# A change to a kernel

A Trainium2 kernel in Tile. Each change is traced through the code before it is run; then its result is given, and at the end why.

## The inputs

From the reference program:

~~~python
D_MODEL = 1024
BATCH = 1
SEQ = 512
DEPTH = 2
DEC_BATCH = 8
DEC_SEQ = 8
PAST_LEN = 256
PAGE_SIZE = 128
BRANCH_WIDTH = D_MODEL // 2
N_BRANCH = 3
S5_WIDTH = BRANCH_WIDTH
S5_GROUP = 16
S5_GROUPS = S5_WIDTH // S5_GROUP
S5_STATE = 64
FOX_HEAD_DIM = 64
FOX_HEADS = BRANCH_WIDTH // FOX_HEAD_DIM
FOX_WIDTH = FOX_HEADS * FOX_HEAD_DIM
Q_BLOCK = 128
SSD_WIDTH = BRANCH_WIDTH
SSD_HEAD_DIM = 64
SSD_HEADS = SSD_WIDTH // SSD_HEAD_DIM
SSD_GROUPS = 2
SSD_STATE = 128
SSD_CONV = 4
SSD_CHUNK = 128
SSD_CONV_DIM = SSD_WIDTH + 2 * SSD_GROUPS * SSD_STATE
D_IN = N_BRANCH * D_MODEL + S5_WIDTH + 3 * FOX_WIDTH + FOX_HEADS + SSD_WIDTH + SSD_CONV_DIM + SSD_HEADS
D_FF = ((8 * D_MODEL // 3 + 127) // 128) * 128
N_EXPERTS = 8
TOP_K = 2
D_FF_EXPERT = D_MODEL
N_DENSE = (DEPTH + 1) // 2
N_MOE = DEPTH // 2
ALPHA = (2 * DEPTH) ** 0.25
BETA = (8 * DEPTH) ** -0.25
LN_EPS = 1e-5
RMS_EPS = 1e-5
kernel_name = 'hybrid_s5_fox_ssd_decoder_step'
~~~

## The kernel

This version passes the check below. Parts that the changes do not touch are left out, as marked.

~~~python
import math
from contextlib import ExitStack, nullcontext
import concourse.bass as bass
import concourse.tile as tile
from concourse import mybir
from concourse._compat import with_exitstack
F32 = mybir.dt.float32
F32R = mybir.dt.float32r
I32 = mybir.dt.int32
U32 = mybir.dt.uint32
AF = mybir.ActivationFunctionType
OP = mybir.AluOpType
AX = mybir.AxisListType
ET = mybir.EngineType
PSUM = bass.MemoryType.PSUM
DRAM = bass.MemoryType.DRAM
P = 128
D = 1024
NP_ = 512
NB, NS = 8, 8
T = NP_ + NB * NS
HF = T // 2
KT = D // P
# ... lines 24 to 26 left out
C_GATE, C_U, C_Q, C_K, C_V, C_FG, C_Z, C_XBC, C_DT = 0, 3072, 3584, 4096, 4608, 5120, 5128, 5640, 6664
DFF = 2816
NE, FE = 8, 1024
CAP = 176
# ... lines 31 to 43 stand in the diff
    act, dve, pool, pe, sp = nc.scalar, nc.vector, nc.gpsimd, nc.tensor, nc.sync
    consts = ctx.enter_context(tc.tile_pool(name="consts", bufs=1))
    wk = ctx.enter_context(tc.tile_pool(name="wk", bufs=2))
    ps = ctx.enter_context(tc.tile_pool(name="ps", bufs=1, space=PSUM))
    dr = ctx.enter_context(tc.tile_pool(name="dr", bufs=1, space=DRAM))
    xx = ctx.enter_context(ExitStack())
# ... lines 50 to 56 stand in the diff
        return U("A", shape, dt, name)
    def SW(name="s"):
        return U("S", [P, 512], F32, name)
    def phase(name, **bufs):
        st_ = ExitStack()
        cur["pool"] = st_.enter_context(tc.tile_pool(name=name, bufs=1, reuse_waits="tile"))
        cur["bufs"] = bufs
        return st_
    def W5(name="w"):
        return U("W", [P, 512], F32, name)
    def V5(name="v"):
        return wk.tile([P, 512], F32, name=name, tag="v5", bufs=4)
    def MM(n=HF, name="mm"):
        return ps.tile([P, 512], F32, name=name, tag="mm", bufs=2)
    def PX(name="px"):
        return ps.tile([P, 512], F32, name=name, tag="px", bufs=2)
    def PA(name="pa"):
        return ps.tile([P, 512], F32, name=name, tag="pa", bufs=1)
    def PF(name="pf"):
        return ps.tile([P, 512], F32, name=name, tag="pf", bufs=2)
    def P5(name="p5"):
        return ps.tile([P, 512], F32, name=name, tag="p5", bufs=1)
    def cp(out, in_):
        return act.activation(out, in_, AF.Copy)
    def mul(e, out, a, b):
        return e.tensor_tensor(out, a, b, op=OP.mult)
# ... lines 83 to 86 left out
    def stt(out, a, s, b, op0, op1):
        dve.scalar_tensor_tensor(out, a, s, b, op0=op0, op1=op1)
# ... lines 89 to 96 left out
    def bc(ap, axis, n):
        u = ap.unsqueeze(axis)
        shp = list(u.shape)
        shp[axis] = n
        return u.to_broadcast(shp)
    def dexp(out, x, n):
        ki_ = wk.tile([P, 80], I32, name="eki", bufs=1)
        f = wk.tile([P, 3, 80], F32, name="ef", bufs=1)
# ... lines 105 to 133 left out
    pidx = consts.tile([P, 1], I32, name="pidx")
    pool.iota(pidx, pattern=[[0, 1]], base=0, channel_multiplier=1)
    pb_i = consts.tile([P, 1], I32, name="pb_i")
    dve.tensor_scalar(pb_i, pidx, 3, None, op0=OP.arith_shift_right)
# ... lines 138 to 182 left out
    dve.tensor_scalar(me_i, pidx, 4, 1, op0=OP.arith_shift_right, op1=OP.bitwise_and)
# ... lines 184 to 193 left out
    sp.dma_start(out=pgt, in_=pt_flat.unsqueeze(0).to_broadcast([P, 16]))
    pgi = []
# ... lines 196 to 198 left out
        dve.tensor_tensor(t, t, pidx.to_broadcast([P, 16]), op=OP.add)
# ... lines 200 to 209 left out
        sp.dma_start(out=xt[:n], in_=src)
    def x_tr(i):
        n = P if i < 4 else 64
        xt = xts[i]
        for k0 in (0, 4):
            pt = (PX, PF)[k0 // 4]("xp")
            pv = pt.rearrange("p (k t) -> p k t", k=4)
            for k in range(4):
                tr(pv[:, k, :n], xt[:n, (k0 + k) * P:(k0 + k + 1) * P], n)
            s = slice(i * P, i * P + n)
            split(xh[:, k0:k0 + 4, s], xl[:, k0:k0 + 4, s], pv[:, :, :n])
# ... lines 221 to 223 left out
    def wload(src, c0, ncol, kt, after=None):
# ... lines 225 to 231 left out
        if after is not None:
            tc.add_manual_dep(i_.ins, after.ins.name, mybir.DependencyInfo(
                mybir.DependencyClass.Sync, mybir.DependencyReason.DATA), reason="gather first")
        return raw
    def wsplit(raw, ncol, kt, e=None):
        w = []
        for a in range(0, kt, 4):
            n = min(4, kt - a)
# ... lines 240 to 245 left out
            if e is None:
# ... lines 247 to 250 left out
            w.append((hi, lo))
        return w
    def mm3(outs, w, kt, x, sls, st=True, sp_=True, m=P):
        for o, s in zip(outs, sls):
            for k in range(kt):
                wh_, wl_ = w[k // 4]
# ... lines 257 to 263 stand in the diff
        for hs in (((0,), (1,)) if by_half else ((0, 1),)):
            for j in range(ncol // P):
                w = wsplit(first.pop(0) if first else wload(src, c0 + j * P, P, kt), P, kt)
                o = [MM()[:, :HF] for h in hs]
                mm3(o, w, kt, x, [HS[h] for h in hs])
# ... lines 269 to 271 left out
    KZ = [dr.tile([4, P, 256], F32, name=f"KZ{l}") for l in range(2)]
    KD = [dr.tile([4, P, 2, 512], F32, name=f"KD{l}") for l in range(2)]
    QD = [dr.tile([4, P, 2, 512], F32, name=f"QD{l}") for l in range(2)]
    VD = [dr.tile([4, P, 512], F32, name=f"VD{l}") for l in range(2)]
    XD = [dr.tile([8, P, T], F32, name=f"XD{l}") for l in range(2)]
    FD = [dr.tile([4, P, T], F32, name=f"FD{l}") for l in range(2)]
    YS = [dr.tile([4, P, T], F32, name=f"YS{l}") for l in range(2)]
    MD = [dr.tile([8, P, T], F32, name=f"MD{l}") for l in range(2)]
    GD = [dr.tile([24, P, T], F32, name=f"GD{l}") for l in range(2)]
    ZD = [dr.tile([4, P, T], F32, name=f"ZD{l}") for l in range(2)]
    CD = [dr.tile([P, 2, 16, 144], F32, name=f"CD{l}") for l in range(2)]
    BD = [dr.tile([P, 16, 2, P], F32, name=f"BD{l}") for l in range(2)]
    UD = [dr.tile([512, 576], F32, name=f"UD{l}") for l in range(2)]
    YD = [dr.tile([512, 576], F32, name=f"YD{l}") for l in range(2)]
    CTD = [dr.tile([8, 512], F32, name=f"CTD{l}") for l in range(2)]
    a8 = [consts.tile([P, 2, 8, 16], F32, name=f"a8{l}") for l in range(2)]
    def cmul(e, orr, oi, ar, ai, br_, bi, t):
        mul(e, orr, ar, br_)
        mul(e, t, ai, bi)
        sub(e, orr, orr, t)
# ... lines 292 to 298 stand in the diff
        for i, nm in enumerate(("s5_lam_re", "s5_lam_im")):
            sp.dma_start(out=lam[:, i, :].rearrange("p (a n) -> p a n", a=2),
                         in_=A[nm][l].rearrange("(a g) n -> g a n", a=2))
        ldt = wk.tile([P, 16], F32, name="ldt", bufs=1)
        for a in range(2):
            sp.dma_start(out=ldt[a * 64:(a + 1) * 64],
                         in_=A["s5_log_dt"][l, a * 16:(a + 1) * 16].unsqueeze(0).to_broadcast([64, 16]))
        dq = wk.tile([P, 4], F32, name="dq", bufs=1)
        dl = lamt[:4, 256:384]
# ... lines 308 to 320 stand in the diff
        bb = s5b[:, 0:512].rearrange("p (i g c) -> p i g c", i=2, g=16)
        cc = s5b[:, 512:1024].rearrange("p (i g c) -> p i g c", i=2, g=16)
        lr, li, dt, th, mag, kf, r, rc, wv, sn, cs, ar, ai, nr, den, qr, qi, t1 = [sm[:, i] for i in range(18)]
# ... lines 324 to 330 left out
        ki = wk.tile([P, 16], I32, name="ki", bufs=1)
# ... lines 332 to 337 left out
        stt(r, kf, -c1, th, OP.mult, OP.add)
        stt(r, kf, -c2, r, OP.mult, OP.add)
        stt(r, kf, -c3, r, OP.mult, OP.add)
        lim = 3.1415925
        for src, off, dst in ((r, 0.0, sn), (r, math.pi / 2, cs)):
# ... lines 343 to 367 left out
        def powers(t, i1):
            tmp = wk.tile([P, 4, 16], F32, name="ptmp", bufs=1)
            for s, n in ((1, 1), (2, 2), (4, 4)):
                o = i1 + s
                m = lambda q: bc(t[:, q, i1 + s - 1, :], 1, n)
                v = lambda q: t[:, q, i1:i1 + n, :]
                cmul(e, t[:, 0, o:o + n, :], t[:, 1, o:o + n, :], m(0), m(1), v(0), v(1), tmp[:, :n])
# ... lines 375 to 390 stand in the diff
        cp(s5b[:, 512:1024], pt)
        bbd = []
        for i in range(2):
            t_ = V5("bbd").rearrange("p (g a c) -> p g a c", g=16, a=2)
            pool.memset(t_, 0.0)
# ... lines 396 to 408 stand in the diff
            mul(en, o0, cr, pr_)
            mul(en, t_, ci, pi_)
            sub(en, o0, o0, t_)
            mul(en, o1, cr, pi_)
            mul(en, t_, ci, pr_)
            stt(o1, o1, -1.0, t_, OP.mult, OP.subtract)
# ... lines 415 to 421 stand in the diff
                    tr(pt[:, g * P:(g + 1) * P], bm[:, i, g].rearrange("p s c -> p (s c)"), P)
                cp(bo[:, :, i, :], pt.rearrange("p (g c) -> p g c", g=4))
            pool.dma_start(out=BD[l][:, gs], in_=bo)
            pt = P5()
            for g in range(4):
                for i in range(2):
                    pe.matmul(pt[g * 32:(g + 1) * 32, 0:P], lhsT=bbd[i][:, q * 4 + g].rearrange("p a c -> p (a c)"),
                              rhs=ca[:, i, g, 0:8].rearrange("p t c -> p (t c)"), start=(i == 0), stop=(i == 1))
            kz = wk.tile([P, HF], F32, name="kz", tag="v288", bufs=4)
            pool.memset(kz[:, 0:P], 0.0)
# ... lines 432 to 437 stand in the diff
            for s in range(8):
                act.dma_start(out=uc[a][s * 16:(s + 1) * 16],
                              in_=UD[l].rearrange("(g c) (s k) -> s c g k", c=16, s=8)[7 - s, :, a * 16:(a + 1) * 16])
        V = [UA([P, 16, 73], name=f"V{i}") for i in range(2)]
        s5s = V5("s5s")
        s5f = V5("s5f")
        vs = [s5s[:, i * P:(i + 1) * P].rearrange("p (g b) -> p g b", g=16) for i in range(2)]
        h0 = [s5s[:, (2 + i) * P:(3 + i) * P] for i in range(2)]
        for i, nm in enumerate(("state_s5_re", "state_s5_im")):
            sh = wk.tile([P, HF], F32, name="sh", tag="v288", bufs=4)[:, 0:P]
            for a in range(2):
                act.dma_start(out=sh[:, a * 64:(a + 1) * 64],
                              in_=A[nm][l].rearrange("b (a g) n -> a b g n", a=2)[a])
# ... lines 451 to 455 left out
        for q in range(4):
            bm = UA([P, 4, 2, P], name="bmu")
            act.dma_start(out=bm, in_=BD[l][:, q * 4:q * 4 + 4])
            for i in range(2):
                pt = P5()
                pv = pt[:, :288].rearrange("p (g k) -> p g k", g=4)
# ... lines 462 to 495 left out
        for b in range(1, 8):
            C = [bc(V[i][:, :, 8 + b * 8], 2, 7) for i in range(2)]
# ... lines 498 to 531 left out
        for q in range(4):
# ... lines 533 to 540 left out
            for a in range(2):
                tu = tus[:, a:8:2]
                pt = P5()
                pv = pt[:, :288].rearrange("p (g k) -> p g k", g=4)
# ... lines 545 to 548 left out
                yv = yg[a][:, q * 4:q * 4 + 4, :]
# ... lines 550 to 598 left out
    def load_params(l):
        params_dma(l)
        params_tr(l)
    def params_dma(l):
        prow[l] = rows = V5("prow")[:104, 0:P]
        for nm, r0, n in (("b_gate", R_BG, 24), ("ln1_g", R_L1G, 8), ("ln1_b", R_L1B, 8), ("ln2_g", R_L2G, 8),
                          ("ln2_b", R_L2B, 8), ("ssd_conv_w", R_CW, 32), ("ssd_conv_b", R_CB, 8),
                          ("s5_b_glu", R_GLU, 4), ("ssd_norm_w", R_NW, 4)):
            s = A[nm][l]
            if len(s.shape) == 2:
                s = s.rearrange("a b -> (a b)")
            sp.dma_start(out=rows[r0:r0 + n], in_=s.rearrange("(r c) -> r c", c=P))
        for i, nm in enumerate(("b_fgate", "ssd_dt_bias", "ssd_a_log", "ssd_d")):
            sp.dma_start(out=tokp[l][:, i * 8:(i + 1) * 8], in_=A[nm][l].unsqueeze(0).to_broadcast([P, 8]))
    def params_tr(l):
        rows = prow[l]
        pt = PX()
        tr(pt[:, :104], rows, 104)
        cp(prm[l], pt[:, :104])
        dve.tensor_scalar(prm[l][:, R_BG:R_BG + 24], prm[l][:, R_BG:R_BG + 24], 0.5, None, op0=OP.mult)
        dve.tensor_scalar(prm[l][:, R_CW:R_CB + 8], prm[l][:, R_CW:R_CB + 8], 0.5, None, op0=OP.mult)
        dve.tensor_scalar(prm[l][:, R_NW:R_NW + 4], prm[l][:, R_NW:R_NW + 4], 0.5, None, op0=OP.mult)
# ... lines 621 to 627 stand in the diff
            if h == 0:
                us[j] = wk.tile([P, 8, 72], F32, name="us", tag="xp", bufs=4)
            ov = o.rearrange("p (k s) -> p s k", s=8)
            for a, b, k0 in (((0, 36, 8),), ((0, 28, 44), (28, 36, 0)))[h]:
                cp(us[j][:, :, k0:k0 + b - a], ov[:, :, a:b])
            if h == 1:
                i_ = pool.dma_start(out=UD[l][j * P:(j + 1) * P].rearrange("p (s k) -> p s k", s=8), in_=us[j])
                if j == 0:
                    S["late"] = i_
            for at, f in hooks:
                if (j, h) == at:
                    f()
        colblocks(A["w_in"][l], C_U, 512, 8, X, ev_u, by_half=True, first=first)
    def mixer(l):
        w_in = A["w_in"][l]
        raw = wload_fd(w_in)
        w = wsplit(raw, 16, 8)
        fd = wk.tile([16, T], F32, name="fd", tag="xp", bufs=4)
        o = [MM()[:16, :HF] for h in range(2)]
        mm3(o, w, 8, X, HS, m=16)
        for h in range(2):
            cp(fd[:, HS[h]], o[h])
        pt = PX()
        pv = pt[:, :80].rearrange("p (i c) -> p i c", c=16)
# ... lines 652 to 675 left out
        stt(ss[:, 2], ss[:, 2], 2.0, ss[:, 0], OP.mult, OP.mult)
        lf1 = lf.rearrange("p i a h -> p (i a h)")
        stt(lf1, lf1, 0.0, ss[:, 2], OP.max, OP.add)
# ... lines 679 to 681 left out
        S["lf"] = lf
        cs8 = wk.tile([P, 8, 24], F32, name="cs8", bufs=1)
        pt = PX()
        for j0 in (0, 4):
            cst = W5("cst")
            act.dma_start(out=cst[:24], in_=A["state_conv"][l].rearrange("b j c -> (b j) c")[:, j0 * P:j0 * P + 512])
            for j in range(4):
                tr(pt[:, (j0 + j) * 24:(j0 + j + 1) * 24], cst[:24, j * P:(j + 1) * P], 24)
        cp(cs8.rearrange("p a b -> p (a b)"), pt[:, :192])
# ... lines 691 to 700 stand in the diff
        fillers(l)
        y5 = s5_glu(l, *sg)
        yv = hilo(y5)
        fill_z(l, 4 - NZ[l], NZ[l])
        merge5(l, yv)
    def dense(src, c0, kt, x, hs=(0, 1)):
        w = wsplit(wload(src, c0, P, kt), P, kt)
        o = [MM()[:, :HF] for h in hs]
        mm3(o, w, kt, x, [HS[h] for h in hs])
        return o
    def kqv_fox(l, w_in):
        kS, qS = S["kS"], S["qS"] = [wk.tile([P, 4, 64], F32, name=n, bufs=1) for n in ("kS", "qS")]
        vn = S["vn"] = wk.tile([P, 512], F32, name="vn", bufs=1)
        pool.memset(vn[64:], 0.0)
        vS = wk.tile([P, HF], F32, name="vS", tag="h288", bufs=4)[:, 0:256].rearrange("p (j t) -> p j t", j=4)
        def tok(v, out, D_):
# ... lines 717 to 719 left out
            d = wk.tile([P, T], F32, name="tok", tag="xp", bufs=4)[:, 0:512]
# ... lines 721 to 724 left out
        def kqv(j):
            cs = slice(j * P, (j + 1) * P)
            ov = lambda oi: O[oi][l, 0].rearrange("(i p) h d -> p i (h d)", p=P)[:, :, cs]
            ts = []
# ... lines 729 to 754 left out
        pt = PF()
# ... lines 756 to 759 left out
        pt = PF()
# ... lines 761 to 814 left out
        for hp in range(4):
# ... lines 816 to 824 left out
            for h2 in range(2):
                for i in range(4):
                    pend.append(((hp, i, h2), front(hp, i, h2)))
                    if len(pend) > FLAG:
                        u_, r_ = pend.pop(0)
                        back(*u_, r_)
        for u_, r_ in pend:
            back(*u_, r_)
    def lag(units, front, back, n):
        pend = []
        for u in units:
            pend.append((u, front(*u)))
            if len(pend) > n:
                u_, r_ = pend.pop(0)
# ... lines 839 to 854 stand in the diff
                if l == 0:
                    pool.tensor_copy(lmv[64:, :, k, e], bc(ident[64:, 64:128].rearrange("p (s e q) -> p s e q", s=4, e=2)[:, :, e], 2, 2))
                pool.tensor_tensor(lmv[:64, :, k, e], l4[:, 2 * k:2 * k + 2].unsqueeze(1).unsqueeze(3).to_broadcast([64, 4, 2, 8]),
                                   bc(mq.rearrange("p (s e q) -> p s e q", s=4, e=2)[:, :, e], 2, 2), op=OP.mult)
        yt = U("ST", [P, 512], name="yfs")[:, 0:256].rearrange("p (k b q) -> p k b q", k=4, b=8)
        def front(bp):
# ... lines 861 to 865 left out
            for e in range(2):
                c0 = bp * 16 + e * 8
                dve.tensor_tensor(qbv[:, e, :, e], bc(qS[:, :, c0:c0 + 8], 2, 2),
                                  hm2.unsqueeze(1).unsqueeze(3).to_broadcast([P, 4, 2, 8]), op=OP.mult)
                for g in range(2):
                    dve.tensor_copy(lx[:, g, :, e],
                                    bc(lfp[:, bp * 4 + 2 * e + g].rearrange("p (k h) -> p k h", k=4), 3, 8))
            vpg = {}
            sc = PA()[:, :320]
# ... lines 875 to 956 left out
                xpt[j] = wk.tile([P, 603], F32, name="xp", tag="xp", bufs=4)
# ... lines 958 to 989 left out
    def ssd(l):
# ... lines 991 to 995 left out
        pt = PX()
# ... lines 997 to 1000 left out
        pt = PX()
# ... lines 1002 to 1014 left out
        def front(i):
            n = P if i < 4 else 64
            ts = slice(i * P, i * P + n)
# ... lines 1018 to 1056 left out
        def back(i, r_):
            XC, xdd, bt, yt = r_
            n = P if i < 4 else 64
            ts = slice(i * P, i * P + n)
# ... lines 1061 to 1133 left out
    def ssd_sample(l, adt, XC, xdd, bt, yo, h0s):
        adx = SW("adx")
        pool.tensor_copy(adx[:64].rearrange("p (h d) -> p h d", h=8), bc(adt[:64, 4, :], 2, 64))
        pt = PX()
# ... lines 1138 to 1142 left out
        for g in range(2):
# ... lines 1144 to 1154 left out
            for q in range(2):
# ... lines 1156 to 1167 left out
                for bh in range(2):
# ... lines 1169 to 1171 left out
                    mul(dve, hv, hv, bc(eto[:, hp, bh * 4:bh * 4 + 4], 2, P))
                    add(dve, hv, hv, pt.rearrange("p (b n) -> p b n", b=4))
                act.dma_start(out=hdst[hp], in_=t_)
    def wload_fd(w_in):
        raw = wt_([P, 8, P], F32, "wr")
# ... lines 1177 to 1188 stand in the diff
    def fill_z(l, j0, n):
        def ev_z(j, h, o):
            j += j0
            t_ = wk.tile([P, HF], F32, name="zt_", tag="h288", bufs=4)
            act.activation(t_, o, AF.Tanh, scale=0.5)
            stt(t_, t_, 1.0, o, OP.add, OP.mult)
            act.dma_start(out=ZD[l][j, :, HS[h]], in_=t_)
        if n:
# ... lines 1197 to 1239 stand in the diff
        for j in range(4):
            t = wk.tile([P, T], F32, name="yft", tag="xp", bufs=4)
            pool.dma_start(out=t, in_=FD[l][j])
            split(yh[j // 2][:, j % 2], yl[j // 2][:, j % 2], t)
        return YV(yh, yl)
    def hilo(y):
        yh = [UA([P, 2, T], F32R, name=f"yh{i}") for i in range(2)]
        yl = [UA([P, 2, T], F32R, name=f"yl{i}") for i in range(2)]
# ... lines 1248 to 1251 left out
    def xsum(h, j):
        t = U("XS", [P, HF], F32, name="xsum")
        add(dve if h else pool, t, xh[:, j, HS[h]].bitcast(F32), xl[:, j, HS[h]].bitcast(F32))
        return t
    def psum_(e, tiles, t):
        e.tensor_tensor(t, tiles[0], tiles[1], op=OP.add)
        for x in tiles[2:]:
            e.tensor_tensor(t, t, x, op=OP.add)
    class Norm:
# ... lines 1261 to 1267 left out
        def ready(self, j):
            R = self.R
# ... lines 1270 to 1277 left out
        def finish(self, pr, g0, b0, ecol, out, mid=None):
            R, h = self.R, self.h
# ... lines 1280 to 1288 left out
            pv = PX()
# ... lines 1290 to 1339 left out
    def ffn():
# ... lines 1341 to 1364 left out
        for c, (f0, f1) in enumerate(((0, 8), (8, 15), (15, NF))):
# ... lines 1366 to 1371 left out
            if r is None:
                r = [U("R", [P, 2, T], name=f"rf{i}") for i in range(4)]
            last = f1 == NF
            for hs in (((0,), (1,)) if last else ((0, 1),)):
                nrm = Norm(r, hs[0]) if last else None
                for j in range(8):
                    o = [MM()[:, :HF] for h in hs]
                    for a in range(f0, f1, 8):
                        b = min(a + 8, f1)
                        w = wsplit(wload(wd_[a * P:b * P], j * P, P, b - a), P, b - a)
                        mm3(o, w, b - a, (HV(0, a), HV(1, a)), [HS[h] for h in hs], st=(a == f0), sp_=(b == f1))
                    for h, o_ in zip(hs, o):
                        r_ = r[j // 2][:, j % 2, HS[h]]
                        if c == 0:
                            stt(r_, xsum(h, j), ALPHA, o_, OP.mult, OP.add)
                        else:
                            add(dve, r_, r_, o_)
                    if last:
                        nrm.ready(j)
# ... lines 1391 to 1397 stand in the diff
        mhl = [V2([U("M", [P, 2, T], F32R, name=f"m{q}{i}") for i in range(4)]) for q in "hl"]
        merge(l, yf, ys, mhl)
        mixer_out(l, mhl, out, done)
    with phase("mix0", **MA):
        for i in range(3):
            x_dma(i)
        uw = [wload(A["w_in"][0], C_U + j * P, P, 8) for j in range(2)]
        for i in (3, 4):
# ... lines 1406 to 1423 stand in the diff
    M = {}
    def route_init():
        M["wr"] = U("RW", [P, 8, 8], F32, name="rtw")
        pool.dma_start(out=M["wr"], in_=A["moe_w_router"][0].rearrange("(k p) e -> p k e", p=P))
# ... lines 1428 to 1435 stand in the diff
        M["sw"] = consts.tile([P, 2, 8], F32, name="rsw")
        M["io"] = io = U("W", [P, CAP], F32, name="io")
        pool.iota(io.bitcast(I32), pattern=[[1, CAP]], base=0, channel_multiplier=0)
        pool.tensor_copy(io, io.bitcast(I32))
        M["tl7"] = consts.tile([P, 2], F32, name="tl7")
    def route_prep():
        wb = U("RW", [P, 8, 8], F32, name="rtb")
        mul(dve, wb, M["wr"], bc(prm[1][:, R_L1B:R_L1B + 8], 2, 8))
        mul(dve, M["wr"], M["wr"], bc(prm[1][:, R_L1G:R_L1G + 8], 2, 8))
        pt = PX()
# ... lines 1446 to 1448 left out
    def route_mid(h, o, rs):
        if not h:
            M["lg"] = wk.tile([P, T], F32, name="lg", tag="xp", bufs=4)
        mul(dve, M["lg"][:8, HS[h]], o, rs[:8])
# ... lines 1453 to 1467 left out
    def route():
        sc = U("C", [P, 640], name="rsc")
        pt = PX()
        L = sc[:, 0:40].rearrange("p (a b) -> p a b", a=5)
# ... lines 1472 to 1482 left out
        ef = sc[:, 120:130].rearrange("p (a b) -> p a b", a=2)
# ... lines 1484 to 1494 left out
        pt = PX()
# ... lines 1496 to 1499 left out
        rp = sc[:, 378:388].rearrange("p (a b) -> p a b", a=2)
# ... lines 1501 to 1509 left out
        pl = PX()
        n_ = 0
        for c in range(2):
            for i in range(5):
                s_ = wk.tile([P, CAP], F32R, name="rsel", tag="h288", bufs=4)
                (dve, dve)[i % 2].tensor_scalar(s_, io, rp[:, c, i:i + 1], None, op0=OP.is_equal)
                pe.matmul(pl[:8, 0:CAP], lhsT=oht[:, c, i], rhs=s_, start=(n_ == 0), stop=(n_ == 9))
                n_ += 1
        ps_ = sc[:8, 440:440 + CAP]
        dve.tensor_copy(ps_, pl[:8, 0:CAP])
        pl = PX()
        for q in range(2):
            tr(pl[:CH_, q * 8:q * 8 + 8], ps_[:, q * CH_:(q + 1) * CH_], 8)
        tl = M["tl"]
        dve.tensor_scalar(tl[:CH_].rearrange("p q e -> p (q e)"), pl[:CH_, 0:16], -1.0, 0.0, op0=OP.add, op1=OP.max)
        M["tlx"] = dve.tensor_copy(M["tl7"][:CH_], pl[:CH_, 7:16:8])
        mc = sc[:, 425:426]
        dve.tensor_reduce(mc, pt[:, 64:72], axis=AX.X, op=OP.max)
        last_ = dve.tensor_copy(M["mci"][:, 0:1], mc)
        with tc.issue_after(last_.ins):
            dve.tensor_copy(M["mci"][:, 1:], pt[:, 64:72])
# ... lines 1531 to 1540 stand in the diff
            dexp(de, de, 5)
# ... lines 1542 to 1559 stand in the diff
            pool.indirect_dma_start(out=M["sw"][:CH_, q, e:e + 1], out_offset=None, in_=WT,
                                    in_offset=bass.IndirectOffsetOnAxis(ap=M["tw"][:CH_, q, e:e + 1], axis=0))
    def gather(tl0, tl1, tag="G"):
        g0, g1 = U(tag, [P, D], name="g0"), U(tag, [P, D], name="g1")
        pool.indirect_dma_start(out=g0[:CH_], out_offset=None, in_=X1D,
                                in_offset=bass.IndirectOffsetOnAxis(ap=tl0, axis=0))
        M["g1"] = pool.indirect_dma_start(out=g1[:CH_], out_offset=None, in_=X1D,
                                          in_offset=bass.IndirectOffsetOnAxis(ap=tl1, axis=0))
        return g0, g1
    def tokens(g):
        xe = U("XE", [P, 8, 2, CAP], F32R, name="xe")
        g0, g1 = g
        for k in range(0, 8, 2):
            pt = PX()
            pv = pt[:, :2 * CAP].rearrange("p (k t) -> p k t", k=2)
            for q in range(2):
                for i, g_ in enumerate((g0, g1)):
                    tr(pv[:, q, i * CH_:(i + 1) * CH_], g_[:CH_, (k + q) * P:(k + q + 1) * P], CH_)
            M["xs", k] = split(xe[:, k:k + 2, 0], xe[:, k:k + 2, 1], pv)
        return xe
    def expert(e, xe, dst, hook=None, pre=(), hold=(), last=None, defer=False, sw=None):
# ... lines 1581 to 1591 left out
            t = wk.tile([P, CAP], F32, name=name, tag="h288", bufs=4)
# ... lines 1593 to 1596 left out
        for f in range(8):
# ... lines 1598 to 1607 left out
            u_ = both(ou, "eu")
# ... lines 1609 to 1613 left out
        def back(j, y_):
# ... lines 1615 to 1623 left out
            if dst:
                dve.tensor_scalar(y1[:CH_, js], pt[:CH_, P:2 * P], sw[:CH_, 1], None, op0=OP.mult)
            else:
                act.activation(y1[:CH_, js], pt[:CH_, P:2 * P], AF.Copy, scale=sw[:CH_, 1])
                for q, y in enumerate((y0, y1)):
                    stt(yl[q][:CH_, js], pt[:CH_, q * P:(q + 1) * P], sw[:CH_, q], y[:CH_, js].bitcast(F32),
                        OP.mult, OP.subtract)
        def front(j):
            w = wsplit(wload(wd_, j * P, P, 8), P, 8)
            o = (MM, PF)[j % 2]()[:, :2 * CAP]
            mm2(o, w, he)
            if hook:
                hook(j, (y0, y1), None if dst else yl)
# ... lines 1637 to 1640 left out
            if j:
                back(j - 1, p_)
        def finish():
# ... lines 1644 to 1650 stand in the diff
        return (y0, y1), yl if not dst else None
    def overflow():
        cnt = nc.values_load(M["mci"][0:1, 0:1], min_val=0, max_val=T)
        with tc.If(cnt > CAP):
            dve.memset(M["warm"][:, 0:1], 1.0)
            z = U("CX", [P, D], name="tlz")[:, 0:NE * LT // P].bitcast(I32)
            dve.memset(z, 0)
            pool.dma_start(out=TL.rearrange("(p c) o -> p (c o)", p=P), in_=z)
            for c in range(2):
                for i in range(5):
                    n = P if i < 4 else 64
                    off = bass.IndirectOffsetOnAxis(ap=M["rows"][:n, 0, c, i:i + 1], axis=0)
                    pool.indirect_dma_start(out=TL, out_offset=off, in_=tokid[:n, i:i + 1], in_offset=None)
            z = U("CX", [P, D], name="yoz")
            pool.memset(z, 0.0)
            for i in range(0, NE * NOV * CAP, P):
                (sp, act)[i // P % 2].dma_start(out=YO[i:i + P], in_=z)
            with tc.For_i(0, NE) as e:
                for c in range(NOV):
                    ne = nc.values_load(M["mci"][0:1, bass.ds(e + 1, 1)], min_val=0, max_val=T)
                    with tc.If(ne > (c + 1) * CAP):
                        ti = wk.tile([P, 2], I32, name="ti", bufs=1)
                        r0 = e * LT + (c + 1) * CAP
                        for q in range(2):
                            pool.dma_start(out=ti[:CH_, q:q + 1], in_=TL[bass.ds(r0 + q * CH_, CH_)])
                        expert(e, tokens(gather(ti[:CH_, 0:1], ti[:CH_, 1:2], "CX")),
                               (YO, e * (NOV * CAP) + c * CAP))
            for i in range(5):
                n = P if i < 4 else 64
                xt = U("CX", [P, D], name="cx")
                sp.dma_start(out=xt[:n], in_=X1D[i * P:i * P + n])
# ... lines 1682 to 1701 stand in the diff
        pool.tensor_copy(io, io.bitcast(I32))
        for q in range(2):
            dve.tensor_scalar(sl[:CH_, q], io[:CH_], M["tl7"][:CH_, q:q + 1], None, op0=OP.is_equal)
        M["sl"] = sl
    CH = (slice(0, 512), slice(512, 768), slice(768, 1024))
    def csum(i, c, yy):
        n = P if i < 4 else 64
        xt = M["cx", i]
        pt = (PF if c == 0 or i % 2 else MM)()[:n, 0:CH[c].stop - CH[c].start]
        for q in range(2):
            for v in yy:
                pe.matmul(pt, lhsT=M["sl"][:CH_, q, i * P:i * P + n], rhs=v[q][:CH_, CH[c]],
                          start=(q == 0 and v is yy[0]), stop=(q == 1 and v is yy[1]))
        if c == 0:
            M["cbs", i] = wk.tile([P, 4, 6], F32, name="cbs", bufs=5)
        add(dve, xt[:n, CH[c]], pt, xt[:n, CH[c]])
        for u in range(CH[c].start, CH[c].stop, 256):
            dve.bn_stats(M["cbs", i][:n, u // 256], xt[:n, u:u + 256])
# ... lines 1720 to 1727 left out
    def combine(yy):
# ... lines 1729 to 1731 left out
        for i in range(5):
            n = P if i < 4 else 64
            xt = M["cx", i]
# ... lines 1735 to 1756 left out
    with phase("moe", XE=2, HE=2, G=4, YT=2, CX=5):
# ... lines 1758 to 1763 left out
        with tc.issue_after(M["pl"].ins), tc.issue_after(M["x1"].ins), tc.issue_after(M["tlx"].ins):
            pre = [(lambda w: lambda: w)(wsplit(x, P, 8, pool if i < NPP else None)) for i, x in enumerate(pre[:NPS])] + \
# ... lines 1766 to 1772 left out
        def wsplit2(x):
            with tc.issue_after(M["xs", 2].ins):
                return wsplit(x, P, 8)
        xe_ = {}
        def ahead(e):
            def hook(j, y, yl):
                if j == 1 and e < NE - 1:
                    slot_weights(e + 1)
                if e == NE - 1:
                    combine_part(j, y, yl)
                elif j == 4:
# ... lines 1784 to 1799 stand in the diff
        combine(yy)
_INS = ['x_prompt', 'x_sample', 'cache_k', 'cache_v', 'cache_logf', 'page_table', 'state_s5_re', 'state_s5_im',
        'state_conv', 'state_ssd', 'w_in', 'b_gate', 'b_fgate', 's5_lam_re', 's5_lam_im', 's5_log_dt', 's5_b_re',
        's5_b_im', 's5_c_re', 's5_c_im', 's5_d', 's5_w_glu', 's5_b_glu', 'ssd_conv_w', 'ssd_conv_b', 'ssd_dt_bias',
# ... lines 1804 to 1809 left out
def kernel(**inputs):
# ... lines 1811 to 1816 left out
    arrays, ins = {}, {}
    for name in _INS:
        a = _np.ascontiguousarray(inputs[name])
        arrays[f"in_{name}_dram"] = a
        ins[name] = nc.dram_tensor(f"in_{name}_dram", a.shape, _mybir.dt.from_np(a.dtype), kind="ExternalInput").ap()
# ... lines 1822 to 1826 left out
~~~

## The check

Each version is built for the chip and then run in the instruction-level simulator with its race detector on. The run must end, and the outputs must be finite and agree with the reference within bounds. A version can fail by a data race, a semaphore race, a deadlock, NaN or inf, wrong values, a read of memory that it has not written, or a refusal by the build. The simulator fills memory that was never written with NaN and refuses most reads of bytes that still belong to an earlier tile. Tile gives a tile its slot at its first write; tiles of one tag take their slots in the order in which the code first writes them, while other ready work may be reordered; a deadlock over slots is found when the kernel is built. The race detector takes semaphore waits and drains, with what follows from them, as order. Queue order serves between TensorE's matmuls and transposes, except in the row-tile case below; on another engine it does not order a compute instruction's write after an earlier compute instruction's read, whatever the distance. It also counts as data races, when nothing orders them, two engines on one PSUM bank and 32-partition quadrant, reads included; two matmuls from different row tiles of one tiling mode into one bank and quadrant; and two Pool instructions in which different Q7 cores both read or both write the same 16 partitions, the cores being counted from each operand's start partition. A wait on an engine's compute instruction covers its earlier compute instructions. Most reads of SBUF or PSUM bytes last written under another tensor's name are refused, padding included.

## Change 1, to the kernel above

~~~diff
--- before.py
+++ after.py
@@ -31,13 +31,13 @@
 CH_ = CAP // 2
 NOV = -(-(576 - CAP) // CAP)
 LT = (NOV + 1) * CAP
-ZR = (NE - 1) * CAP
 FLAG, SLAG, ZLAG = 3, 1, 1
 CD_ = 768
 NPRE, NPS, NPP = 5, 2, 1
 LAGE = 1
 NZ = (1, 1)
 SPILL = ((0,), (0,))
+GLEAD = 3
 @with_exitstack
 def decoder_step(ctx, tc, A, O):
     nc = tc.nc
@@ -50,7 +50,7 @@
     xp_ = xx.enter_context(tc.tile_pool(name="xx", bufs=1))
     wp = xx.enter_context(tc.tile_pool(name="wp", bufs=2))
     ctx.enter_context(tc.manual_schedule(engines={ET.SP}))
-    cur = {}
+    cur, S = {}, {}
     def U(tag, shape, dt=F32, name="u"):
         return cur["pool"].tile(shape, dt, name=name, tag=tag, bufs=cur["bufs"][tag])
     def UA(shape, dt=F32, name="u"):
@@ -257,7 +257,7 @@
                 a = k % 4
                 pe.matmul(o, lhsT=wh_[:, a, :m], rhs=x[0][:, k, s], start=(st and k == 0), stop=False)
                 pe.matmul(o, lhsT=wh_[:, a, :m], rhs=x[1][:, k, s], start=False, stop=False)
-                pe.matmul(o, lhsT=wl_[:, a, :m], rhs=x[0][:, k, s], start=False, stop=(sp_ and k == kt - 1))
+                S["mm"] = pe.matmul(o, lhsT=wl_[:, a, :m], rhs=x[0][:, k, s], start=False, stop=(sp_ and k == kt - 1))
     HS = (slice(0, HF), slice(HF, T))
     def colblocks(src, c0, ncol, kt, x, evac, by_half=False, first=()):
         first = list(first)
@@ -292,7 +292,7 @@
         mul(e, oi, ar, bi)
         mul(e, t, ai, br_)
         add(e, oi, oi, t)
-    def s5_prep(l):
+    def s5_steps(l):
         e = dve
         lamt = V5("lam")
         lam = lamt[:16, 0:256].rearrange("p (i n) -> p i n", i=2)
@@ -308,13 +308,27 @@
         dv = A["s5_d"][l].rearrange("(a q g c) -> a q g c", a=2, q=4, g=4)
         for a in range(2):
             sp.dma_start(out=dl.rearrange("p (g a c) -> p g a c", g=4, a=2)[:, :, a], in_=dv[a])
+        bl = V5("bl").rearrange("p (i g c) -> p i g c", i=2, c=16)
+        for i, nm in enumerate(("s5_b_re", "s5_b_im")):
+            for a in range(2):
+                sp.dma_start(out=bl[a * 64:(a + 1) * 64, i], in_=A[nm][l, a * 16:(a + 1) * 16].rearrange("g n c -> n g c"))
+        cl = V5("cl").rearrange("p (i g c) -> p i g c", i=2, g=2)
+        for i, nm in enumerate(("s5_c_re", "s5_c_im")):
+            for a in range(2):
+                sp.dma_start(out=cl[:, i, :, a * 64:(a + 1) * 64],
+                             in_=A[nm][l, a * 16:(a + 1) * 16].rearrange("(h g) c n -> (g c) h n", h=2))
+        yield
         pt = P5()
         for i in range(2):
             tr(pt[:, i * 16:(i + 1) * 16], lam[:, i, :], 16)
         tr(pt[:, 32:36], dl, 4)
         s5a = UA([P, 1152], name="s5a")
         s5b = UA([P, 1152], name="s5b")
-        s5t = U("R" if l else "A", [P, 1152], name="s5t")
+        if l:
+            s5t = U("R", [P, 1152], name="s5t")
+            s5u = s5t[:, 576:1088]
+        else:
+            s5t, s5u = U("T", [P, 8, P], name="s5t").rearrange("p a b -> p (a b)"), V5("s5u")
         sm = s5a[:, 0:384].rearrange("p (a g) -> p a g", g=16)
         pw = s5a[:, 384:672].rearrange("p (i t g) -> p i t g", i=2, t=9)
         t256 = s5t[:, 0:256].rearrange("p (g c) -> p g c", g=16)
@@ -375,16 +389,7 @@
         powers(pw, 1)
         e.tensor_copy(a8[l][:, :, 0, :], pw[:, :, 8, :])
         powers(a8[l], 0)
-        bl = V5("bl").rearrange("p (i g c) -> p i g c", i=2, c=16)
-        for i, nm in enumerate(("s5_b_re", "s5_b_im")):
-            for a in range(2):
-                sp.dma_start(out=bl[a * 64:(a + 1) * 64, i], in_=A[nm][l, a * 16:(a + 1) * 16].rearrange("g n c -> n g c"))
         cmul(e, bb[:, 0], bb[:, 1], bc(qr, 2, 16), bc(qi, 2, 16), bl[:, 0], bl[:, 1], t256)
-        cl = V5("cl").rearrange("p (i g c) -> p i g c", i=2, g=2)
-        for i, nm in enumerate(("s5_c_re", "s5_c_im")):
-            for a in range(2):
-                sp.dma_start(out=cl[:, i, :, a * 64:(a + 1) * 64],
-                             in_=A[nm][l, a * 16:(a + 1) * 16].rearrange("(h g) c n -> (g c) h n", h=2))
         pt = P5()
         for i in range(4):
             tr(pt[:, i * P:(i + 1) * P], cl[:, i // 2, i % 2, :], P)
@@ -396,13 +401,15 @@
             for a in range(2):
                 pool.tensor_copy(t_[a * 64:(a + 1) * 64, :, a], bb[a * 64:(a + 1) * 64, i])
             bbd.append(t_)
-        for q in range(4):
+        yield
+        cb = {}
+        def tables(q):
             gs = slice(q * 4, q * 4 + 4)
             ca = UA([P, 2, 4, 9, 16], name="ca")
             bm = UA([P, 2, 4, 8, 16], name="bm")
             en = dve
             t_ = s5t[:, 0:576].rearrange("p (g t c) -> p g t c", g=4, t=9)
-            t2_ = s5t[:, 576:1088].rearrange("p (g t c) -> p g t c", g=4, t=8)
+            t2_ = s5u.rearrange("p (g t c) -> p g t c", g=4, t=8)
             cr, ci = bc(cc[:, 0, gs], 2, 9), bc(cc[:, 1, gs], 2, 9)
             pr_, pi_ = [bc(pw[:, i, :, gs].rearrange("p t g -> p g t"), 3, 16) for i in range(2)]
             o0, o1 = ca[:, 0], ca[:, 1]
@@ -415,7 +422,11 @@
             cmul(dve if l else pool, bm[:, 0], bm[:, 1], pr_[:, :, 0:8], pi_[:, :, 0:8],
                  bc(bb[:, 0, gs], 2, 8), bc(bb[:, 1, gs], 2, 8), t2_)
             pool.dma_start(out=CD[l][:, :, gs, :], in_=ca.rearrange("p i g t c -> p i g (t c)"))
-            bo = UA([P, 4, 2, P], name="bo")
+            cb[q] = ca, bm
+        def products(q):
+            gs = slice(q * 4, q * 4 + 4)
+            ca, bm = cb.pop(q)
+            bo = UA([P, 4, 2, P], name="bo") if l else U("T", [P, 8, P], name="bo").rearrange("p (g i) s -> p g i s", g=4)
             for i in range(2):
                 pt = P5()
                 for g in range(4):
@@ -432,6 +443,16 @@
             cp(kz[:, P + 16:2 * P], pt[:, 16:P])
             stt(kz[:, P:P + 16], id16, dq[:, q:q + 1], pt[:, 0:16], OP.mult, OP.add)
             pool.dma_start(out=KZ[l][q], in_=kz[:, 0:256])
+        for q in range(4):
+            tables(q)
+            yield
+            if q:
+                products(q - 1)
+                yield
+        products(3)
+    def s5_prep(l):
+        for _ in s5_steps(l):
+            pass
     def s5_scan_and_out(l):
         uc = [UA([P, 16, 72], name=f"uc{i}") for i in range(2)]
         for a in range(2):
@@ -621,7 +642,6 @@
         dve.tensor_scalar(bglu[l], prm[l][:, R_GLU:R_GLU + 4], 0.5, None, op0=OP.mult)
         dexp(tokp[l][:, 16:24], tokp[l][:, 16:24], 8)
         dve.tensor_scalar(tokp[l][:, 16:24], tokp[l][:, 16:24], -1.0, None, op0=OP.mult)
-    S = dict(nc=nc)
     def u_proj(l, hooks=(), first=()):
         us = {}
         def ev_u(j, h, o):
@@ -691,10 +711,13 @@
         S["cs8"] = cs8
         if l:
             u_proj(l)
+        else:
+            for j in range(8):
+                gate_out(l, 0, j)
+                with tc.issue_after(S["mm"].ins):
+                    next(s5g, None)
         conv(l, w_in)
         ssd(l)
-        if l == 0:
-            s5_prep(0)
         kqv_fox(l, w_in)
         sg = s5_scan_and_out(l)
         fox_sample(l)
@@ -839,16 +862,20 @@
                 back(*u_, r_)
         for u_, r_ in pend:
             back(*u_, r_)
+    lfps = {}
+    def gather_logs(l):
+        lfps[l] = lfp = wk.tile([P, 16, 8], F32, name="lfp", bufs=2)
+        clf = A["cache_logf"].rearrange("l n p h -> (l n p) h")
+        for i in range(16):
+            pool.indirect_dma_start(out=lfp[:, i, :], out_offset=None, in_=clf,
+                                    in_offset=bass.IndirectOffsetOnAxis(ap=pgi[l][:, i:i + 1], axis=0))
     def fox_sample(l):
         kS, qS, vn = S["kS"], S["qS"], S["vn"]
         lf = S["lf"]
-        lfp = wk.tile([P, 16, 8], F32, name="lfp", bufs=1)
-        clf = A["cache_logf"].rearrange("l n p h -> (l n p) h")
+        lfp = lfps[l]
         ck = A["cache_k"].rearrange("l n p h d -> (l n p) (h d)")
         cv = A["cache_v"].rearrange("l n p h d -> (l n p) (h d)")
         off = lambda i: bass.IndirectOffsetOnAxis(ap=pgi[l][:, i:i + 1], axis=0)
-        for i in range(16):
-            pool.indirect_dma_start(out=lfp[:, i, :], out_offset=None, in_=clf, in_offset=off(i))
         l4 = lf[:64, 4, 0, :]
         for k in range(4):
             for e in range(2):
@@ -1177,12 +1204,17 @@
         for i, c in enumerate((C_FG, C_DT)):
             sp.dma_start(out=raw[:, :, i * 8:(i + 1) * 8], in_=w_in[:, c:c + 8].rearrange("(k p) c -> p k c", p=P))
         return raw
-    def gate(l, br_, j, tag=None):
+    def gtile(tags=None):
+        if tags:
+            return [U(q, [P, HF], F32, name="gt") for q in tags]
+        t = wk.tile([P, T], F32, name="gt", tag="xp", bufs=4)
+        return [t[:, HS[h]] for h in range(2)] + [t]
+    def gate_out(l, br_, j):
+        act.dma_start(out=GD[l][br_ * 8 + j], in_=gate(l, br_, j)[2])
+    def gate(l, br_, j, tags=None):
         o = dense(A["w_in"][l], br_ * 1024 + j * P, 8, X)
-        t = []
+        t = gtile(tags)
         for h in range(2):
-            t.append(U(tag, [P, HF], F32, name="gt") if tag else
-                     wk.tile([P, HF], F32, name="gt", tag="h288", bufs=4))
             c0 = R_BG + br_ * 8 + j
             act.activation(t[h], o[h], AF.Tanh, scale=0.5, bias=prm[l][:, c0:c0 + 1])
         return t
@@ -1197,43 +1229,49 @@
             colblocks(A["w_in"][l], C_Z + j0 * P, n * P, 8, X, ev_z)
     def fillers(l):
         for br_ in SPILL[l]:
-            for j in range(8):
-                for h, t in enumerate(gate(l, br_, j)):
-                    act.dma_start(out=GD[l][br_ * 8 + j, :, HS[h]], in_=t)
+            for j in range(8 if l or br_ else 0):
+                gate_out(l, br_, j)
         fill_z(l, 0, 4 - NZ[l])
-    def gated(l, br_, j, yv):
+    def gated(l, br_, j, yv, t):
         wb = A[("w_branch_s5", "w_branch_fox", "w_branch_ssd")[br_]][l]
-        tag = "GT" if br_ else None
-        if br_ in SPILL[l]:
-            t = []
-            for h in range(2):
-                t.append(U(tag, [P, HF], F32, name="gt") if tag else
-                         wk.tile([P, HF], F32, name="gt", tag="h288", bufs=4))
-                pool.dma_start(out=t[h], in_=GD[l][br_ * 8 + j, :, HS[h]])
-        else:
-            t = gate(l, br_, j, tag)
         o = dense(wb, j * P, 4, yv)
         for h in range(2):
             stt(t[h], t[h], 1.0, o[h], OP.add, OP.mult)
         return t
     def merge5(l, yv):
         for j in range(8):
-            t = gated(l, 0, j, yv)
-            for h in range(2):
-                act.dma_start(out=MD[l][j, :, HS[h]], in_=t[h])
+            t = gtile()
+            pool.dma_start(out=t[2], in_=GD[l][j])
+            act.dma_start(out=MD[l][j], in_=gated(l, 0, j, yv, t)[2])
     def merge(l, yf, ys, mhl):
+        seq = [(2, j) for j in range(8)] if 1 in SPILL[l] else \
+            [(1, 0), (1, 1), (1, 2)] + [x for j in range(5) for x in ((1, j + 3), (2, j))] + [(2, 5), (2, 6), (2, 7)]
+        ready = {}
+        def gates(n):
+            while seq and len(ready) < n:
+                u = seq.pop(0)
+                ready[u] = gate(l, *u, ("GT", "GT"))
         def front(j):
             m5 = wk.tile([P, T], F32, name="m5", tag="xp", bufs=4)
             pool.dma_start(out=m5, in_=MD[l][j])
-            t = gated(l, 1, j, yf)
+            if 1 in SPILL[l]:
+                t = gtile(("XS", "SQ"))
+                for h in range(2):
+                    pool.dma_start(out=t[h], in_=GD[l][8 + j, :, HS[h]])
+            else:
+                gates(GLEAD)
+                t = ready.pop((1, j))
+            t = gated(l, 1, j, yf, t)
             for h in range(2):
                 add(dve, m5[:, HS[h]], m5[:, HS[h]], t[h])
             return m5
         def back(j, m5):
-            t = gated(l, 2, j, ys)
+            gates(GLEAD)
+            t = gated(l, 2, j, ys, ready.pop((2, j)))
             for h in range(2):
                 add(dve, m5[:, HS[h]], m5[:, HS[h]], t[h])
                 split(mhl[0][:, j, HS[h]], mhl[1][:, j, HS[h]], m5[:, HS[h]])
+        gates(GLEAD)
         lag([(j,) for j in range(8)], front, back, 3)
     def load_yf(l):
         yh, yl = [[U("C", [P, 2, T], F32R, name=f"yf{q}{i}") for i in range(2)] for q in "hl"]
@@ -1391,7 +1429,7 @@
                 if last:
                     nrm.finish(prm[0], R_L2G, R_L2B, 0, to_x)
     MA = dict(A=7, K=1, Q=1, V=1, S=5, SR=7, ST=2, T=3, W=4, CB=2, YO=3)
-    MB = dict(C=8, M=8, W=2, L=2, RW=2, XS=3, SQ=3, GT=4)
+    MB = dict(C=8, M=8, W=2, L=2, RW=2, XS=3, SQ=3, GT=6)
     def mixer_end(l, out, done=None):
         yf = load_yf(l)
         ys = gate_z(l, A["w_in"][l])
@@ -1406,18 +1444,20 @@
             x_dma(i)
         for i in range(3):
             x_tr(i)
-        u_proj(0, (((0, 0), lambda: x_tr(3)), ((1, 0), lambda: x_tr(4)), ((2, 0), lambda: params_dma(0)),
-                   ((0, 1), lambda: params_tr(0))), uw)
+        gather_logs(0)
+        s5g = s5_steps(0)
+        u_proj(0, (((0, 0), lambda: x_tr(3)), ((1, 0), lambda: x_tr(4)), ((1, 0), lambda: params_dma(0)),
+                   ((2, 0), lambda: next(s5g)), ((0, 1), lambda: params_tr(0)), ((1, 1), lambda: next(s5g))), uw)
         mixer(0)
     with phase("mix0b", **MB):
         mixer_end(0, to_x)
     with phase("ffn", A=5, H=10, R=4, L=2, XS=2, SQ=3):
         load_params(1)
         s5_prep(1)
+        gather_logs(1)
         ffn()
     X1D = dr.tile([T, D], F32, name="X1D")
-    X1C = dr.tile([T, D], F32, name="X1C")
-    YB = dr.tile([ZR + 1, D], F32, name="YB")
+    X1C = dr.tile([T + CAP, D], F32, name="X1C")
     WT = dr.tile([T * NE, 1], F32, name="WT")
     YO = dr.tile([NE * NOV * CAP, D], F32, name="YO")
     TL = dr.tile([NE * LT, 1], I32, name="TL")
@@ -1428,8 +1468,12 @@
         brt = consts.tile([P, 8], F32, name="brt")
         pool.dma_start(out=brt, in_=A["moe_b_router"][0].unsqueeze(0).to_broadcast([P, 8]))
         M["brt"] = brt
-        M["rows"] = consts.tile([P, 3, 2, 5], I32, name="rrow")
-        M["wts"] = consts.tile([P, 4, 2, 5], F32, name="rwt")
+        M["rows"] = consts.tile([P, 2, 2, 5], I32, name="rrow")
+        M["wts"] = consts.tile([P, 2, 2, 5], F32, name="rwt")
+        M["ts"] = consts.tile([P, 2, 8], I32, name="rts")
+        M["sl1"] = consts.tile([P, 2], F32, name="rsl1")
+        for q in range(2):
+            dve.tensor_scalar(M["sl1"][:, q:q + 1], pidx, T + 1.0 + q * CH_, None, op0=OP.add)
         M["tl"] = consts.tile([P, 2, 8], I32, name="rtl")
         M["mci"] = consts.tile([P, 1 + NE], I32, name="rmci")
         M["tw"] = consts.tile([P, 2, 8], I32, name="rtw8")
@@ -1531,10 +1575,14 @@
             rows, wts = M["rows"], M["wts"]
             tq = sc[:, 400:410].rearrange("p (a b) -> p a b", a=2)
             stt(rows[:, 0], ef, float(LT), rp, OP.mult, OP.add)
-            dve.tensor_scalar(wts[:, 1], rp, float(CAP), None, op0=OP.is_lt)
-            dve.tensor_scalar(wts[:, 2], rp, float(CAP), None, op0=OP.is_ge)
+            dve.tensor_scalar(wts[:, 1], rp, float(CAP), None, op0=OP.is_ge)
             dve.tensor_scalar(tq, rp, float(-CAP), 0.0, op0=OP.add, op1=OP.max)
-            stt(rows[:, 2], ef, float(NOV * CAP), tq, OP.mult, OP.add)
+            stt(rows[:, 1], ef, float(NOV * CAP), tq, OP.mult, OP.add)
+            v_ = pl[:CH_, 0:16]
+            u_ = sc[:CH_, 440:456]
+            stt(u_.rearrange("p (q e) -> p q e", q=2), v_.rearrange("p (q e) -> p q e", q=2), 0.0, bc(M["sl1"][:CH_], 2, 8),
+                OP.is_equal, OP.mult)
+            stt(M["ts"][:CH_].rearrange("p q e -> p (q e)"), v_, -1.0, u_, OP.add, OP.add)
             wt = wts[:, 0]
             de = sc[:, 410:415]
             sub(dve, de, mx[:, :, 1], mx[:, :, 0])
@@ -1542,18 +1590,13 @@
             dve.tensor_scalar(wt[:, 0], de, 1.0, ALPHA, op0=OP.add, op1=OP.mult)
             dve.reciprocal(wt[:, 0], wt[:, 0])
             mul(dve, wt[:, 1], de, wt[:, 0])
-            mul(dve, wts[:, 2], wts[:, 2], wt)
+            mul(dve, wts[:, 1], wts[:, 1], wt)
             for c in range(2):
                 mul(dve, tmp[:, c], oh[:, c], bc(wt[:, c], 2, 8))
             add(dve, tmp[:, 0], tmp[:, 0], tmp[:, 1])
             wtv = WT.rearrange("(t e) o -> t (e o)", e=8)
             act.dma_start(out=wtv[0:512].rearrange("(i p) e -> p i e", p=P), in_=tmp[:, 0, 0:4])
             act.dma_start(out=wtv[512:T], in_=tmp[:64, 0, 4])
-            dve.tensor_scalar(wts[:, 3], ef, NE - 1.0, None, op0=OP.is_lt)
-            mul(dve, wts[:, 1], wts[:, 1], wts[:, 3])
-            stt(tq, ef, float(CAP), rp, OP.mult, OP.add)
-            stt(tq, tq, float(-ZR), wts[:, 1], OP.add, OP.mult)
-            dve.tensor_scalar(rows[:, 1], tq, float(ZR), None, op0=OP.add)
             stt(M["tw"][:CH_], tl[:CH_], 8.0, bc(e8f[:CH_], 1, 2), OP.mult, OP.add)
     def slot_weights(e):
         for q in range(2):
@@ -1644,7 +1687,11 @@
             back(7, r_)
             if dst:
                 for q, y in enumerate((y0, y1)):
-                    act.dma_start(out=dst[0][bass.ds(dst[1] + q * CH_, CH_)], in_=y[:CH_])
+                    if sw is None:
+                        act.dma_start(out=dst[0][bass.ds(dst[1] + q * CH_, CH_)], in_=y[:CH_])
+                    else:
+                        pool.indirect_dma_start(out=X1C, in_=y[:CH_], in_offset=None, compute_op=OP.add,
+                                                out_offset=bass.IndirectOffsetOnAxis(ap=M["ts"][:CH_, q, e:e + 1], axis=0))
         if defer:
             return finish
         finish()
@@ -1682,20 +1729,14 @@
                 for c in range(2):
                     gt = U("CX", [P, D], name="cg")
                     pool.indirect_dma_start(out=gt[:n], out_offset=None, in_=YO,
-                                            in_offset=bass.IndirectOffsetOnAxis(ap=M["rows"][:n, 2, c, i:i + 1], axis=0))
-                    stt(xt[:n], gt[:n], M["wts"][:n, 2, c, i:i + 1], xt[:n], OP.mult, OP.add)
+                                            in_offset=bass.IndirectOffsetOnAxis(ap=M["rows"][:n, 1, c, i:i + 1], axis=0))
+                    stt(xt[:n], gt[:n], M["wts"][:n, 1, c, i:i + 1], xt[:n], OP.mult, OP.add)
                 sp.dma_start(out=X1C[i * P:i * P + n], in_=xt[:n])
     def combine_start():
-        rows = M["rows"]
         for i in range(5):
             n = P if i < 4 else 64
             M["cx", i] = xt = U("CX", [P, D], name="cx")
-            sp.dma_start(out=xt[:n], in_=X1C[i * P:i * P + n])
-        for c in range(2):
-            for i in range(5):
-                n = P if i < 4 else 64
-                pool.indirect_dma_start(out=M["cx", i][:n], out_offset=None, in_=YB, compute_op=OP.add,
-                                        in_offset=bass.IndirectOffsetOnAxis(ap=rows[:n, 1, c, i:i + 1], axis=0))
+            pool.dma_start(out=xt[:n], in_=X1C[i * P:i * P + n])
         sl = U("HE", [P, 2, T], F32R, name="sl")
         io = wk.tile([P, T], F32, name="io", tag="xp", bufs=4)
         pool.iota(io.bitcast(I32), pattern=[[1, T]], base=1, channel_multiplier=0)
@@ -1784,16 +1825,13 @@
                     xe_[e + 1] = tokens(nxt)
             return hook
         fin = None
-        z = U("CX", [P, D], name="zr")
-        pool.memset(z[:1], 0.0)
-        pool.dma_start(out=YB[ZR:ZR + 1], in_=z[:1])
         for e in range(NE):
             xe = xe_[e] if e else tokens(nxt)
             if e == 0:
                 slot_weights(0)
             if e < NE - 1:
                 nxt = gather(*tls(e + 1))
-            fin = expert(e, xe, (YB, e * CAP) if e < NE - 1 else None, ahead(e),
+            fin = expert(e, xe, True if e < NE - 1 else None, ahead(e),
                          pre if e == 0 else (), hold if e == 0 else (),
                          fin if e < NE - 1 else (lambda f=fin: (f(), combine_start())), e < NE - 1, M["sw"][:, :, e:e + 1])
         yy = fin
~~~

### Trace

1. The hunks, in order.
- Constants: `ZR` goes, `GLEAD = 3` comes. `S` moves up. `mm3` records `S["mm"]`.
- `s5_prep` becomes the generator `s5_steps`. The `bl` and `cl` loads (tag v5, bufs 4) move beside `lamt`, before the first `yield`.
- Layer 0: `s5t` takes tag T (3 slots), `s5u` takes tag v5, `bo` takes tag T.
- The q loop splits into `tables` and `products`, lagged by one; `ca` and `bm` are tag A.
- `mixer(0)` runs eight `gate_out` calls with `next(s5g)` before `conv`.
- `gather_logs` moves the `lfp` gathers earlier, bufs 2.
- `gtile`, `gate_out`, `merge5`: gates in one [P, T] tile of tag xp; GD and MD move whole.
- `merge` gets a gate look-ahead on tag GT, 4 → 6 slots.
- Hooks of `u_proj(0)` are reordered.
- MoE: YB goes, X1C grows to T+CAP rows, new `ts` and `sl1`, expert outputs scatter-add into X1C, and `combine_start` only loads X1C.

2. Generator count, layer 0. Yields: after the loads (1), after `bbd` (2), T0 (3), T1 (4), P0 (5), T2 (6), P1 (7), T3 (8), P2 (9), then P3 and the end. That needs 10 `next` calls. The hooks give 2 and the gate loop gives 8, so the tenth runs `products(3)`. `S["mm"]` is set by `mm3` inside `gate` before it is read.

3. Tag v5, layer 0 (4 slots). With `by_half=True` the hooks fire at (0,0), (1,0), (2,0), then (0,1), (1,1).
- First writes: prow at (1,0); lam, bl, cl at (2,0). All 4 slots are held.
- (0,1): `params_tr` transposes prow and frees it.
- (1,1): lam is read by the transposes, bl by `cmul(e, bb…)`, cl by the four `tr`. bbd0 and bbd1 are written by `pool.memset` after these.
- `s5u` is first written in `tables(0)` by `cmul(… t2_)`.
- Live through the gate loop: bbd0, bbd1, s5u, so 3 of 4. The one spare slot serves any v5 user in the left-out lines 652 to 675.

4. Tag v5 and tag A, layer 1, in phase ffn. v5: `load_params(1)` frees prow through `params_tr`; lam, bl and cl follow; `s5u` is a view of `s5t` here, 576:1088 of 1152 columns. The v5 count closes.
Tag A has `A=5`. Can the lagged order live in 5 slots? First writes in order:
- s5a, s5b (2), both read by every `tables` through `pw`, `bb`, `cc`.
- T0: ca0, bm0 (4).
- T1: ca1 (5), then bm1 would be the sixth.

5. What frees a slot for bm1?
- s5a and s5b are read until `tables(3)`, whose ca3 and bm3 come later in the tag order, so neither frees.
- ca1 is read in `products(1)`, after bm1 is traced. Its readers are `pool.dma_start(out=CD…)` and the `pe.matmul(… rhs=ca[:, i, g, 0:8]…)` into a `P5()` tile.
- ca0 and bm0 are read in `products(0)`, which other ready work may pull ahead of bm1's write. That case is followed next.

6. `products(0)` at l = 1, with bm1 waiting. Tag p5 has `bufs=1`.
- i = 0: `pt = P5()`, four `tr` read `bm[:, 0, g]`. Then `cp(bo[:, :, i, :], pt…)` is the first write of `bo = UA(…) if l`, tag A.
- bo0 is first written in the code after bm1, so by tag order it gets its slot after bm1. Even without that order, no A slot is free.
- The single p5 slot frees only after that `cp`. The i = 1 transposes, the last readers of bm0, need the next p5 tile, so bm0 stays held.
- The kz matmuls, the last readers of ca0, need a still later p5 tile, so ca0 stays held. ca1's matmuls are later again.
- The cycle: bm1 needs a slot; ca0 or bm0 must free; that needs p5; p5 needs `cp` into bo0; bo0 needs a slot after bm1.
- Before the change the order was ca, bm, bo per q: 2 + 3 = 5, which is exactly the constant `A=5`. The lag needs s5a, s5b, ca0, bm0, ca1, bm1, bo0 = 7. The `phase("ffn", A=5, …)` line is unchanged in the diff.
- `cur["bufs"]["A"]` is 5 here, since `s5_prep(1)` is called inside that phase. No slot can ever free: a deadlock over slots.

7. The same order at layer 0, `A=7`. bo is on tag T, so tag A holds s5a, s5b and two ca/bm pairs, 6 of 7. T2 comes after P0, which frees ca0 and bm0. Tag T holds s5t plus one bo, 2 of 3; [P, 8, P] is 1024 columns and `t_` uses 0:576. x tiles loaded by `x_dma` have their tag in left-out lines; all `x_tr` are traced before s5a is written.

8. Tag xp in the gate loop: `fd` from `mixer`, then one gt per trip, freed by `act.dma_start(out=GD…)`. The us tiles left through UD. In `merge5`, t is loaded, updated by `stt`, and stored to MD, one per trip in 4 slots. GD[0][0..7] is written by the mixer loop and GD[1][0..7] by `fillers(1)`, where `8 if l or br_` gives 8.

9. GT look-ahead, 6 slots, 2 tiles per gate. `gates(3)` fills (1,0), (1,1), (1,2).
- front0 pops (1,0), leaving 2. front1 adds (1,3), pops (1,1). front2 adds (2,0), pops (1,2). front3 adds (1,4), pops (1,3).
- back0 adds (2,1), pops (2,0). front4 adds (1,5), pops (1,4). back1 adds (2,2), pops (2,1).
- The pattern holds to front7 and back7; each popped key is present.
- At most 3 gates, 6 tiles, are live, and a popped gate is consumed by the adds before the next one is needed.
- SBUF: +2 × 1152 B for GT, +512 B for lfp; the total cannot be formed.

10. Scatter indices. For an empty slot `v_ == 0`: u = sl1 = p + 577 + 88q, and ts = −1 + u = 576 + p + 88q, at most 576 + 87 + 88 = 751 < 752 rows. For a filled slot ts = token − 1 of the one-based value, unique within an expert. `u_ = sc[:88, 440:456]` overwrites `ps_` after its transposes, on the same tile, so it is tracked.
- Rows 576 to 751 of X1C have no printed writer. The accumulate reads them; they are never loaded by `combine_start`. Whether the simulator objects to that read is not settled here.
- The Trainium skill, "DMA: Bandwidth & Descriptors", says an accumulating DMA is a GpSimd feature, needs unique destination indices, and must wait for other accesses of the same bytes. The queue is `pool`, the indices are unique, and X1C is a `dr.tile` whose accesses Tile tracks.

11. Weighing. The tag A shortage in phase ffn follows from printed lines and holds on every schedule, because the p5 tile with one slot ties the release of ca0 and bm0 to the write of bo0. It is met at build, before any run. The unwritten dump rows of X1C are a possible later fault that the run would not reach. The forecast is a deadlock over slots found by the build.

Verdict before the run: it deadlocks (chance of passing: 6 in 100).

### Result

The version deadlocked.

~~~text
DeadlockException: Deadlock detected!
Tile sh_17286 (needed by I-17287, InstDMACopy from kernel.py::470) is waiting for a slot of tag 'v288' of pool 'wk' (bufs=4); all of that tag's slots are held by kz_9165, kz_9208, kz_9251, kz_9279.
Tile p5_9149 (needed by I-9150, InstMatmult from kernel.py::204) is waiting for a slot of tag 'p5' (without tag= or offset=, a tile's tag is its name) of pool 'ps' (bufs=1); all of that tag's slots are held by p5_9143.
Tile bm_9128 (needed by I-9135, InstTensorTensor from kernel.py::82) is waiting for a slot of tag 'A' of pool 'ffn' (bufs=5); all of that tag's slots are held by bm_9113, ca_9112, ca_9127, s5a_8973, s5b_8974.
Tile xsum_10967 (needed by I-10968, InstTensorTensor from kernel.py::84) is waiting for a slot of tag 'XS' of pool 'ffn' (bufs=2); all of that tag's slots are held by xsum_10901, xsum_10904.
Tile rf3_10444 (needed by I-10903, InstTensorScalarPtr from kernel.py::88) is waiting for a slot of tag 'R' of pool 'ffn' (bufs=4); all of that tag's slots are held by rf0_10441, rf1_10442, rf2_10443, s5t_8975.
Tile mm_10907 (needed by I-10919, InstMatmult from kernel.py::258) is waiting for a slot of tag 'mm' (without tag= or offset=, a tile's tag is its name) of pool 'ps' (bufs=2); all of that tag's slots are held by mm_10841, mm_10842.
Tile wh_11035 (needed by I-11037, InstActivation from kernel.py::80) is waiting for a slot of tag 'wh' (without tag= or offset=, a tile's tag is its name) of pool 'wp' (bufs=4); all of that tag's slots are held by wh_10911, wh_10915, wh_10975, wh_10979.
Tile wr_11235 (needed by I-11236, InstDMACopy from kernel.py::231) is waiting for a slot of tag 'wr' (without tag= or offset=, a tile's tag is its name) of pool 'wp' (bufs=3); all of that tag's slots are held by wr_11033, wr_11104, wr_11164.
If the tiles on a line above must be live at the same time, raise bufs= for their tag or give some of them another tag.
[cut]
~~~

## Trying a fix

Step 6 found this fault: bm_9128 waits for tag A of pool 'ffn', whose five slots are s5a_8973, s5b_8974, ca_9112, bm_9113 and ca_9127, while p5_9149 waits behind p5_9143. Layer 1 must finish products(q) before tables(q + 1); A=7 would instead add 9216 bytes per partition.

~~~diff
--- before.py
+++ after.py
@@ -444,11 +444,13 @@
             stt(kz[:, P:P + 16], id16, dq[:, q:q + 1], pt[:, 0:16], OP.mult, OP.add)
             pool.dma_start(out=KZ[l][q], in_=kz[:, 0:256])
+        lead = 0 if l else 1
         for q in range(4):
             tables(q)
             yield
-            if q:
-                products(q - 1)
+            if q >= lead:
+                products(q - lead)
                 yield
-        products(3)
+        if lead:
+            products(3)
     def s5_prep(l):
         for _ in s5_steps(l):
~~~

Layer 1 returns to the order ca, bm, bo for each q: two held tiles plus three make five, so p5_9143 can be copied out and the kz tiles drain. Layer 0 keeps its lag and its ten steps. No space is added. The main risk is a hidden second fault: the accumulate into the unwritten rows 576 to 751 of X1C, or a later slot count in merge or the MoE phase. Chance of passing: 64 in 100.

The patched version passed the check.

The run confirms that the alternating order removes the cycle in phase ffn and that layer 0 builds with its lag kept; the patched version was not run on a chip. The patch cures the fault. It gives up the lag of `tables` and `products` for layer 1 only. Raising `A=5` to 7 was not tried, so whether that space exists stays open.

## Why change 1 failed

The rule that decides the case is the check's: tiles of one tag get their slots in the order in which the code first writes them, and a shortage that no release can end is found at build. Before the change, `tables` and `products` were one loop body, so each q wrote `ca`, `bm`, `bo` and had its last reads of them traced before the next q wrote any. Two held tiles and these three matched `A=5`.

On a chip. The build stops while the instructions are being ordered, so no program exists and nothing reaches a chip.

The trace in hindsight. Steps 4 to 6 decided it, with the five holders of tag A and the single p5 slot tied to `cp` into `bo`.

Steps 3, 7 and 10 rested in part on left-out lines: other v5 users, the tag of the x tiles, writers of X1C. The patched version leaves those places as the change wrote them and passes. So the layer 0 counts close under the check, and the scatter-add into rows 576 to 751, the doubt of step 10, is accepted by the simulator as written.

To carry over. When a producer/consumer loop is lagged by one in a function that runs under several phases, recount the live tiles of each tag against the `bufs` of every phase, the smallest first. Follow each holder's release through the tiles of other tags that it waits for, such as single-slot PSUM tiles.
